# A change to a kernel

A Trainium2 kernel in Tile. Each change is traced through the code before it is run; then its result is given, and at the end why.

## The inputs

From the reference program:

~~~python
D_MODEL = 1024
BATCH = 1
SEQ = 2048
DEPTH = 1
HEAD_DIM = 64
N_ATTN_HEADS = 12
ATTN_WIDTH = N_ATTN_HEADS * HEAD_DIM
N_FOURIER_GROUPS = 4
FOURIER_GROUP_DIM = 64
FOURIER_WIDTH = N_FOURIER_GROUPS * FOURIER_GROUP_DIM
MIX_WIDTH = ATTN_WIDTH + FOURIER_WIDTH
IN_PROJ_WIDTH = 3 * ATTN_WIDTH + FOURIER_WIDTH
DILATED_PATTERNS = ((128, 1), (512, 4), (2048, 16))
N_REL_BUCKETS = 32
REL_MAX_DISTANCE = 1024
D_FF = 2816
CONV_WIDTH = 3
EPS = 1e-6
NEG_INF = -1e30
kernel_name = "hymba_dilated_fnet_convglu_block"
_first_inputs = setup_inputs
_narrow_inputs = setup_inputs
~~~

The reference program's inputs, by name, type and shape:

~~~text
x: float32 [1, 2048, 1024]
norm_mix_gain: float32 [1, 1024]
w_in: float32 [1, 1024, 2560]
attn_out_gain: float32 [1, 768]
rel_bias_table: float32 [32, 12]
fourier_w: float32 [1, 4, 64, 64]
fourier_b: float32 [1, 4, 64]
fourier_out_gain: float32 [1, 256]
w_out: float32 [1, 1024, 1024]
norm_ffn_gain: float32 [1, 1024]
w_gate: float32 [1, 1024, 2816]
w_val: float32 [1, 1024, 2816]
conv_w: float32 [1, 3, 2816]
conv_b: float32 [1, 2816]
w_down: float32 [1, 2816, 1024]
final_norm_gain: float32 [1024]
~~~

## The kernel

This version passes the check below. Parts that the changes do not touch are left out, as marked.

~~~python
import math
from contextlib import ExitStack
import numpy as np
import concourse.bass as bass
import concourse.tile as tile
import concourse.bass_isa as bass_isa
from concourse import mybir
F32 = mybir.dt.float32
F16 = mybir.dt.float16
BF16 = mybir.dt.bfloat16
I32 = mybir.dt.int32
AF = mybir.ActivationFunctionType
OP = mybir.AluOpType
AX = mybir.AxisListType.X
PSUM = bass.MemoryType.PSUM
DRAM = bass.MemoryType.DRAM
S = 2048
D = 1024
NH = 12
HD = 64
NP = NH // 2
KT = D // 128
# ... lines 23 to 25 left out
NF = DFF // 128
# ... lines 27 to 30 left out
RW = HD + 2
# ... lines 32 to 34 left out
def _shape_constants():
# ... lines 36 to 40 left out
    for b, (_, d) in enumerate(BRANCHES):
# ... lines 42 to 50 left out
                hot[bucket[u], b * 384 + u] = 1.0
            else:
                mask[0, b * 384 + u] = NEG
    r = np.arange(16)[:, None, None]
    i = np.arange(128)[None, :, None]
    s2 = np.arange(128)[None, None, :]
    ang = 2 * np.pi * (((r * s2) % 2048) / 2048 + ((s2 * i) % 128) / 128)
    tw = np.stack([np.cos(ang), np.sin(ang)]) * 2.0 ** 14
    hi = tw.astype(np.float16)
    lo = (tw - hi.astype(np.float64)).astype(np.float16)
    dft = np.stack([hi, lo], 0).transpose(3, 2, 1, 0, 4).copy()
    c = np.arange(64)
    a = 2 * np.pi * ((c[:, None] * c[None, :]) % 64) / 64
    ch = np.zeros((2, 128, 128), np.float32)
    for k, m in enumerate((np.cos(a), np.sin(a))):
        ch[k, :64, :64] = m
        ch[k, 64:, 64:] = m
    return {
        "c_hot": hot,
        "c_mask": mask,
        "c_dft": dft,
        "c_chan": ch.transpose(1, 0, 2).copy(),
        "c_eye": np.eye(128, dtype=np.float32),
    }
def sub(ap, off, dims):
    return bass.AP(tensor=ap.tensor, offset=ap.offset + off, ap=dims)
class Block:
    def __init__(self, tc, io, dbg=None, pairs=NP, stop=None):
        self.tc, self.nc, self.io = tc, tc.nc, io
        self.dbg = dbg or {}
# ... lines 81 to 90 stand in the diff
        s = sm.tile([128, n], F32, name=name + "_s")
        nc.vector.tensor_scalar(s.bitcast(I32), p.bitcast(I32), -1, (254 + up) << 23, op0=OP.mult, op1=OP.add)
        inv = sm.tile([128, n], F32, name=name + "_i")
        nc.vector.tensor_scalar(inv, p, 2.0 ** -up, None, op0=OP.mult)
        return s, inv
    def split(self, hi, lo, src, scale):
        nc = self.nc
        nc.scalar.activation(hi, src, AF.Copy, scale=scale)
        nc.vector.scalar_tensor_tensor(lo, src, scale, hi, op0=OP.mult, op1=OP.subtract)
    def split_w(self, hi, lo, src, scale):
        nc = self.nc
        nc.vector.tensor_scalar(src, src, scale, None, op0=OP.mult)
        nc.scalar.activation(hi, src, AF.Copy)
        nc.gpsimd.tensor_tensor(lo, src, hi, op=OP.subtract)
    def rstd(self, ss, dim, name, unit2=None):
        nc, sm = self.nc, self.small
        n = ss.shape[-1]
        v = sm.tile([128, n], F32, name=name + "_v")
        if unit2 is None:
            nc.vector.tensor_scalar(v, ss, 1.0 / dim, EPS, op0=OP.mult, op1=OP.add)
        else:
            nc.vector.tensor_scalar(v, ss, unit2, 1.0 / dim, op0=OP.mult, op1=OP.mult)
            nc.vector.tensor_scalar(v, v, EPS, None, op0=OP.add)
        y = sm.tile([128, n], F32, name=name + "_y")
        nc.scalar.activation(y, v, AF.Sqrt)
        r = sm.tile([128, n], F32, name=name + "_r")
        nc.vector.reciprocal(r, y)
        t = sm.tile([128, n], F32, name=name + "_t")
        nc.vector.tensor_tensor(t, r, v, op=OP.mult)
# ... lines 120 to 123 left out
    def rsqrt(self, r, v, name):
        nc, sm = self.nc, self.small
# ... lines 126 to 130 left out
        for _ in range(3):
# ... lines 132 to 148 left out
    def run(self):
        tc, nc, io = self.tc, self.nc, self.io
        with ExitStack() as ctx:
# ... lines 152 to 154 left out
            with self.pool("smK", 1) as self.small:
# ... lines 156 to 159 left out
            with ExitStack() as mid:
                ec = mid.enter_context
                self.wst = ec(self.pool("wst", 2))
                with self.pool("smA", 3) as self.small:
                    self.mixer()
                if self.stop in ("attn", "mixer"):
                    nc.sync.dma_start(self.out_ap, self.attn_d[:, :self.pairs * 128] if self.stop == "attn" else self.four_d)
                    self.wp.release()
                    return
                self.small = ec(self.pool("smB", 3))
                self.A0 = ec(self.pool("ga", 1)).tile([128, 7, 2, 4, 128], F16, name="A0")
                self.h2T = ec(self.pool("h2", 1)).tile([128, 2, KT, S], F16, name="h2T")
# ... lines 172 to 176 left out
            with self.pool("smD", 3) as self.small:
# ... lines 178 to 182 left out
    def consts(self):
# ... lines 184 to 194 left out
        with self.tc.tile_pool(name="psc", bufs=1, space=PSUM) as ps:
# ... lines 196 to 201 left out
        for j, (a, b) in enumerate(((R_MIX, R_ATT), (R_ATT, R_FOU), (R_FOU, R_FFN), (R_FFN, R_CW))):
            nc.vector.tensor_reduce(gm[:, j:j + 1], vec[:, a:b], axis=AX, op=OP.max, apply_absolute_value=True)
        s, self.gain_inv = self.pow2(gm, 9, "gain", 4)
        self.gs = c.tile([128, 24], F32, name="gs")
        self.ginv = c.tile([128, 4], F32, name="ginv")
        sm = c.tile([128, 4], F32, name="sm")
# ... lines 208 to 215 left out
    def load_w(self, src, col, width, row_w, kts, tag, up=13, split_pool=None, name=None):
        nc = self.nc
        st = self.wst.tile([128, kts, width], F32, name="wst_" + tag)
        nc.sync.dma_start(st, sub(src, col, [[row_w, 128], [128 * row_w, kts], [1, width]]))
        am = self.small.tile([128, 1], F32, name="am_" + tag)
        nc.vector.tensor_reduce(am, st.rearrange("p k n -> p (k n)"), axis=AX, op=OP.max, apply_absolute_value=True)
        s, inv = self.pow2(am, up, "w" + tag)
        w = split_pool.tile([128, 2, kts, width], F16, name=name or "w_" + tag)
        self.split_w(w[:, 0], w[:, 1], st, s[:, 0:1])
        return w, inv
    def to_T(self, rows_of, dst, kt0, kts, gcol, mk, n_t0, n_t):
        nc = self.nc
        for k in range(kts):
            t = mk()
            for j in range(n_t):
                nc.tensor.transpose(t[:, j * 128:(j + 1) * 128], rows_of[j][:, k * 128:(k + 1) * 128], self.eye)
            sl = slice(n_t0 * 128, (n_t0 + n_t) * 128)
            self.split(dst[:, 0, kt0 + k, sl], dst[:, 1, kt0 + k, sl], t[:, :n_t * 128],
                       self.gs[:, gcol + k:gcol + k + 1])
    def mixer(self):
        tc, nc, io = self.tc, self.nc, self.io
        self.v_d = self.dram.tile([S, NP, 2 * VW], F16, name="v_d")
        self.qk, self.al, self.G = {}, {}, None
        self.acc_d = [None] + [self.dram.tile([NP, S, 2 * RW], F32, name=f"acc_d{b}") for b in (1, 2)]
        with ExitStack() as ctx:
            ec = ctx.enter_context
            hT = tc.alloc_tile_pool(name="hT", bufs=1, side="right", reuse_waits="tile")
            self.hT = hT.tile([128, 2, KT, S], F16, name="hT")
            self.qkp = ec(self.pool("qkp", 1))
            with self.pool("pv", 1) as pv, self.pool("fu", 1) as fu, self.pool("psS", 1, PSUM) as self.ps:
                self.mm_bufs, self.fu = 8, fu
                wv = self.load_w(io["w_in"], 2 * AW, 256, IN_W, KT, "v", split_pool=pv)
                with self.pool("xr", 1, side="right") as xr:
                    self.x_chunk(xr, 0)
                    wf, finv = self.load_w(io["w_in"], 3 * AW, FW, IN_W, KT, "v", split_pool=xr, name="wf")
                    self.finv = self.const.tile([128, 1], F32, name="finv")
# ... lines 252 to 260 stand in the diff
                            self.x_chunk(xr, c)
                            self.values(pv, wv, 0, range(2 * c, 2 * c + 2))
                        self.fourier_in(wf, uT, c)
                        if c == 2:
                            self.channel_map(xr)
                        for _ in range(16):
                            next(qk)()
                with self.pool("bv", 1, side="right") as bv:
                    self.bias_vectors(bv)
                with self.pool("fg", 1, side="right") as fg:
                    v1 = self.v_units(pv, 1)
                    self.fourier(fg, uT, self.finv, v1)
                    for u in v1:
                        u()
                    self.out_weights(fg)
# ... lines 276 to 284 stand in the diff
            self.at = ec(self.pool("at", 1))
            self.ps = ec(self.pool("psA", 1, PSUM))
            self.mm_bufs = 2
            self.attention(hT)
    def mmtile(self):
        return self.ps.tile([128, 512], F32, name="mm", bufs=self.mm_bufs)
    def bias_vectors(self, bv):
        nc, io, c = self.nc, self.io, self.const
        if True:
            hot = bv.tile([32, 1152], F32, name="hot")
            nc.scalar.dma_start(hot, io["c_hot"])
            tab = bv.tile([32, NH], F32, name="tab")
            nc.scalar.dma_start(tab, io["rel_bias_table"])
            mk = bv.tile([NH, 1152], F32, name="mk")
            nc.scalar.dma_start(mk, sub(io["c_mask"], 0, [[0, NH], [1, 1152]]))
            out = bv.tile([NH, 1152], F32, name="bvo")
            for j in range(3):
                t = self.mmtile()
                sl = slice(j * 384, (j + 1) * 384)
                nc.tensor.matmul(t[:NH, :384], tab, hot[:, sl], start=True, stop=True)
                nc.vector.tensor_tensor(out[:, sl], t[:NH, :384], mk[:, sl], op=OP.add)
            one = self.dram.tile([NH, 1152], F32, name="bias_1")
            nc.scalar.dma_start(one, out)
            self.bias_1 = one
            self.bias_d = self.dram.tile([NP, 128, 6 * 384], F32, name="bias_d")
            self.spread_bias(0)
    def spread_bias(self, p):
        if p < self.pairs:
            self.dma(self.bias_d[p], sub(self.bias_1, p * 6 * 384, [[0, 128], [1, 6 * 384]]))
    def x_chunk(self, xr, c):
        nc, io = self.nc, self.io
        rows = []
        for j in range(4):
# ... lines 318 to 321 left out
            ss = self.small.tile([128, 1], F32, name="xss")
# ... lines 323 to 326 left out
        self.to_T(rows, self.hT, 0, KT, R_MIX, self.mmtile, 4 * c, 4)
    def v_units(self, pv, j):
        wv = self.load_w(self.io["w_in"], 2 * AW + 256 * j, 256, IN_W, KT, "v", split_pool=pv)
        for t2 in range(S // 256):
            yield lambda t2=t2: self.values(pv, wv, j, range(t2, t2 + 1))
    def values(self, pv, wv, j, t2s):
        nc, io, hT = self.nc, self.io, self.hT
        w, inv = wv
        if j not in self.v_inv:
            iv = self.const.tile([128, 1], F32, name=f"vinv{j}")
            nc.vector.tensor_scalar(iv, inv, self.ginv[:, 0:1], 2.0 ** 19, op0=OP.mult, op1=OP.mult)
            self.v_inv[j] = iv
        for t2 in t2s:
            o = self.mmtile()
            for a in range(2):
                tok = slice((2 * t2 + a) * 128, (2 * t2 + a + 1) * 128)
                for k in range(KT):
                    self.mm3(o[:, a * 256:(a + 1) * 256], hT[:, 0, k, tok], hT[:, 1, k, tok],
                             w[:, 0, k], w[:, 1, k], k == 0, k == KT - 1)
            v = pv.tile([128, 2, 4, VW], F16, name="vrow", bufs=2)
            nc.gpsimd.memset(v[:, :, :, HD:HD + 1], 1.0)
            nc.gpsimd.memset(v[:, :, :, VW - 1:VW], 0.0)
            for a in range(2):
                oa = o[:, a * 256:(a + 1) * 256].rearrange("p (h d) -> p h d", d=HD)
                self.split(v[:, a, :, 0:HD], v[:, a, :, HD + 1:VW - 1], oa, 2.0 ** -19)
            nc.sync.dma_start(sub(self.v_d, t2 * 256 * NP * 2 * VW + j * 4 * VW,
                                  [[NP * 2 * VW, 128], [128 * NP * 2 * VW, 2], [1, 4 * VW]]),
                              v.rearrange("p a h d -> p a (h d)"))
    def qk_load(self, p):
        st = self.wst.tile([128, 2, KT, 128], F32, name="wst_v")
# ... lines 357 to 367 stand in the diff
        t = al[:, 0:1]
        nc.vector.tensor_tensor(t, inv[:, 0:1], inv[:, 1:2], op=OP.mult)
        nc.vector.tensor_scalar(t, t, self.ginv[:, 0:1], 2.0 ** 38 / 8, op0=OP.mult, op1=OP.mult)
        nc.vector.tensor_scalar(t, t, self.ginv[:, 0:1], None, op0=OP.mult)
# ... lines 372 to 383 stand in the diff
        Kd = qp.tile([128, 2, S], F16, name="Kd", bufs=2)
        Kl = qp.tile([128, S], F16, name="Kl", bufs=2)
        self.qk[p] = (Tq, Kd, Kl)
        keep = {}
        def part(c, i, k):
            sl = slice(c * 512, (c + 1) * 512)
            if k == 0:
                keep["o"] = self.mmtile()
            o = keep["o"]
            self.mm3(o, w[:, i, 0, k], w[:, i, 1, k], hT[:, 0, k, sl], hT[:, 1, k, sl], k == 0, k == KT - 1)
            if k < KT - 1:
                return
            hi = qp.tile([128, 512], F16, name="qkh", bufs=2)
            lo = qp.tile([128, 512], F16, name="qkl", bufs=2) if i == 0 else Kl[:, sl]
            self.split(hi, lo, o, 2.0 ** -19)
            a, b = slice(0, 64), slice(64, 128)
            dst = Tq if i == 0 else Kd
            src = lo if i == 0 else hi
            def put():
                self.dma(dst[a, 0, sl], hi[a])
                self.dma(dst[b, 1, sl], hi[b])
                self.dma(dst[b, 0, sl], src[a])
                self.dma(dst[a, 1, sl], src[b])
            self.after(1, put)
        for c in range(S // 512):
            for i in range(2):
                for k in range(KT):
                    yield lambda c=c, i=i, k=k: part(c, i, k)
    def after(self, n, fn):
        if self.G is None:
            fn()
        else:
            self.timers.setdefault(self.G + n, []).append(fn)
    def load_bias(self, p, b):
        w, off = (256, 0) if b < 2 else (128, 64)
        t = self.at.tile([128, 2, w], F32, name=f"bias{b}", bufs=1 + b // 2)
        for h in range(2):
            base, pitch = p * 128 * 6 * 384 + (3 * h + b) * 384 + 127 + off, 6 * 384 - 1
            self.dma(t[:, h], sub(self.bias_d, base, [[pitch, 128], [1, w]]))
        self.bias[p, b] = t
    def scale_bias(self, p, b):
        self.nc.vector.tensor_scalar(self.bias[p, b], self.bias[p, b], self.al[p][:, 2:3], None, op0=OP.mult)
    def v_blocks(self, p, b):
        d = BRANCHES[b][1]
        v = self.vb[p, b] = self.at.tile([128, 16, 2, VW], F16, name="vb", bufs=2)
        n = S // d // 128
        row = NP * 2 * VW
        for r in range(d) if n > 1 else [0]:
            dims = [[d * row, 128], [128 * d * row, n] if n > 1 else [row, 16], [1, 2 * VW]]
            cnt = n if n > 1 else 16
            self.dma(v[:, r * n:r * n + cnt].rearrange("p n h d -> p n (h d)"),
                     sub(self.v_d, p * 2 * VW + r * row, dims))
    def order(self, p):
        return (2, 1, 0) if p + 1 == self.pairs else (0, 1, 2)
    def plan(self, p):
        at = lambda n, fn: self.timers.setdefault(40 * p + n, []).append(fn)
        n = p + 1
        last = n == self.pairs
        if not last:
            at(0, lambda: self.spread_bias(n))
            for b, load, scale in ((0, 18, 32), (2, 22, 33), (1, 34, 46)):
# ... lines 445 to 453 stand in the diff
            if nxt[0] < self.pairs:
                at(g + 4, lambda nxt=nxt: self.v_blocks(*nxt))
            g += 8 if b == 2 else 16
        if p:
            for q4, load, mix in ((0, 3, 8), (1, 4, 13), (2, 14, 18), (3, 19, 23)):
# ... lines 459 to 470 stand in the diff
        self.timers, self.pipe, self.R0, self.Ro, self.bias, self.vb = {}, [], {}, {}, {}, {}
        self.v_blocks(0, self.order(0)[0])
        for b in range(3):
            self.load_bias(0, b)
            self.scale_bias(0, b)
        self.G = 0
        for p in range(self.pairs):
            self.plan(p)
            fill = self.qk_units(p + 1) if p + 1 < self.pairs else self.fourier
            count = 0
            for b in self.order(p):
                for R, groups, fin in self.batches(p, b):
# ... lines 483 to 490 stand in the diff
                        if p + 2 == self.pairs and count == 36:
                            assert next(fill, None) is None
                            hT.release()
                            self.wp = tc.alloc_tile_pool(name="wp", bufs=1, side="right", reuse_waits="tile")
                            self.fourier = self.fourier_out()
        us = list(self.fourier)
        for _ in range(4):
            for fn in self.timers.pop(self.G, []):
                fn()
            self.step(None, None, us)
            us = []
            self.G += 1
        assert not self.timers
        self.G = None
        self.in_order(i0)
    def batches(self, p, b):
        at = self.at
        if b == 0:
            for q4 in range(4):
                R = at.tile([128, 4, 2, RW], F32, name="R0", bufs=7)
                groups = []
                for g in range(2):
                    m = 4 * q4 + 2 * g - 1
                    tiles = [(1, 0, m if m >= 0 else "edge"), (1, 0, m + 1)]
                    groups += [(tiles, h, 2 * g, g == 1 and h == 1) for h in range(2)]
                self.R0[p, q4] = R
                yield R, groups, None
        elif b == 1:
            for rho in range(4):
                R = at.tile([128, 4, 2, RW], F32, name="R", bufs=3)
# ... lines 521 to 524 left out
                yield R, groups, lambda R=R, rho=rho: self.rows_dma(R, self.acc_d[1], p * S * 2 * RW, 2 * RW, 4, rho,
                                                                    0, slice(0, 3), 3, out=True)
        else:
            for g in range(4):
                R = at.tile([128, 4, 2, RW], F32, name="R", bufs=3)
                tiles = [(16, 4 * g + j, None) for j in range(4)]
                yield R, [(tiles, h, 0, h == 1) for h in range(2)], lambda R=R, g=g: self.dma(
                    sub(self.acc_d[2], p * S * 2 * RW + 4 * g * 2 * RW, [[16 * 2 * RW, 128], [1, 4 * 2 * RW]]),
                    R.rearrange("p t h r -> p (t h r)"))
    def step(self, stages, fin, units):
        self.pipe.append((stages, fin))
        old = self.pipe[-3][0] if len(self.pipe) > 2 else None
        if old:
            old[2]()
        if stages:
            stages[0]()
        if old:
            old[3]()
        for u in units[:1]:
            u()
        if stages:
            stages[1]()
        if len(self.pipe) > 3:
            st, fin = self.pipe.pop(0)
            if st:
                st[4]()
            if fin:
                fin()
        for u in units[1:]:
            u()
    def others(self, p, q4):
        out = self.Ro[p, q4] = []
        for b in (1, 2):
            o = self.at.tile([128, 4, 2, RW], F32, name=f"Ro{b}", bufs=2)
# ... lines 559 to 565 stand in the diff
            self.after(put, store)
        else:
            store()
    def rows0(self, q4):
        return (0, slice(1, 4), 0) if q4 == 0 else (4 * q4 - 1, slice(0, 4), None)
    def rows_dma(self, R, dst, base, row, d, r, m0, full, edge, out=False, w=None):
        w = w or row
        L = S // d
        parts = [(slice(0, 128), full, [[d * row, 128], [128 * d * row, full.stop - full.start], [1, w]],
                  (64 + 128 * m0) * d + r)]
        if edge is not None:
            e = slice(edge, edge + 1)
            parts += [(slice(0, 64), e, [[d * row, 64], [1, w]], r),
                      (slice(64, 128), e, [[d * row, 64], [1, w]], (L - 64) * d + r)]
        for pp, tt, dims, tok in parts:
            v = R[pp, tt]
            v = v.rearrange("p t h r -> p t (h r)") if len(dims) == 3 else v.rearrange("p t h r -> p (t h r)")
            m = sub(dst, base + tok * row, dims)
            if out:
                self.dma(m, v)
            else:
                self.dma(v, m)
    def group(self, p, h, b, tiles, R, t0):
        nc, at, ps = self.nc, self.at, self.ps
        d = BRANCHES[b][1]
        L = S // d
        nk = L // 128
        hs = slice(h * 64, h * 64 + 64)
        def seq(r, j0, n):
            return slice(r + j0 * d, r + (j0 + n - 1) * d + 1, d)
        plan, o = [], 0
        for (_, r, m) in tiles:
# ... lines 598 to 613 left out
        def scores():
            s_ps = ps.tile([128, 512], F32, name="s", bufs=2)
            for (o, wd, _, pieces) in plan:
                for (pp, qs, ks, _) in pieces:
                    nc.tensor.matmul(s_ps[pp, o:o + wd], Tq[:, h, qs], Kd[:, h, ks], start=True, stop=False)
                    nc.tensor.matmul(s_ps[pp, o:o + wd], Tq[hs, h, qs], Kl[hs, ks], start=False, stop=True)
            s_sb = at.tile([128, 512], F32, name="s_sb", bufs=4)
            for j, (o, wd, bc, _) in enumerate(plan):
                nm = R[:, t0 + j, h, RW - 1:RW]
                nc.vector.tensor_tensor_reduce(s_sb[:, o:o + wd], s_ps[:, o:o + wd], bias[:, h, bc:bc + wd],
                                               alpha[:, 1:2], 3.0e38, OP.add, OP.min, nm)
            keep["p"] = s_sb
        def expo():
            s_sb = keep["p"]
            for j, (o, wd, _, _) in enumerate(plan):
                nm = R[:, t0 + j, h, RW - 1:RW]
                nc.scalar.activation(s_sb[:, o:o + wd], s_sb[:, o:o + wd], AF.Exp, scale=-1.0, bias=nm)
        def turn():
            pt = ps.tile([128, 512], F32, name="pt", bufs=2)
            for o in range(0, tot, 128):
                nc.tensor.transpose(pt[:, o:o + 128], keep["p"][:, o:o + 128], self.eye)
            pT = at.tile([128, 2, 512], F16, name="pT", bufs=2)
            nc.scalar.activation(pT[:, 0, :tot], pt[:, :tot], AF.Copy, scale=2.0 ** 14)
            keep["pt"], keep["pT"] = pt, pT
        def rest():
            pt, pT = keep["pt"], keep["pT"]
            nc.vector.scalar_tensor_tensor(pT[:, 1, :tot], pt[:, :tot], 2.0 ** 14, pT[:, 0, :tot],
                                           op0=OP.mult, op1=OP.subtract)
        def sums():
            pT = keep["pT"]
            for j0 in range(0, len(plan), 2):
                av = ps.tile([128, 512], F32, name="av", bufs=2)
                for j in range(2):
                    o, wd, _, pieces = plan[j0 + j]
                    a = j * (HD + 1)
                    for (pp, _, _, blocks) in pieces:
                        for i, n in enumerate(blocks):
                            c = slice(o + i * 128 + pp.start, o + i * 128 + pp.stop)
                            d = av[pp, a:a + HD + 1]
                            self.mm3(d, pT[:, 0, c], pT[:, 1, c], vb[:, n, h, :HD + 1], vb[:, n, h, HD + 1:],
                                     i == 0, i == len(blocks) - 1)
# ... lines 655 to 664 stand in the diff
        e = sm.tile([128, 3, 8], F32, name="mg_e")
# ... lines 666 to 671 stand in the diff
        nc.vector.tensor_tensor(el[:, 0], el[:, 0], el[:, 1], op=OP.add)
        nc.vector.tensor_tensor(el[:, 0], el[:, 0], el[:, 2], op=OP.add)
        rc = sm.tile([128, 8], F32, name="mg_r")
        nc.vector.reciprocal(rc, el[:, 0])
        nc.vector.tensor_scalar(rc, rc, self.v_inv[p // 2], None, op0=OP.mult)
        nc.vector.tensor_tensor(e, e, rc[:, None, :].to_broadcast([128, 3, 8]), op=OP.mult)
        m = at.tile([128, 8, HD], F32, name="mo", bufs=2)
        for i in range(3):
            dst = m if i == 0 else V[i][:, :, :HD]
            eng.tensor_tensor(dst, V[i][:, :, :HD], e[:, i, :, None].to_broadcast([128, 8, HD]), op=OP.mult)
            if i:
                eng.tensor_tensor(m, m, dst, op=OP.add)
        return m
    def fourier_in(self, wf, uT, c):
        sl = slice(c * 512, (c + 1) * 512)
        for j in range(2):
            o = self.mmtile()
            for k in range(KT):
                js = slice(j * 128, (j + 1) * 128)
                self.mm3(o, wf[:, 0, k, js], wf[:, 1, k, js], self.hT[:, 0, k, sl], self.hT[:, 1, k, sl],
                         k == 0, k == KT - 1)
            self.split(uT[j][:, 0, sl], uT[j][:, 1, sl], o, 2.0 ** -19)
    def channel_map(self, xr):
        nc, io, sm = self.nc, self.io, self.small
        ch = xr.tile([128, 2, 128], F32, name="ch")
        nc.sync.dma_start(ch, io["c_chan"])
        wb = xr.tile([128, 2, 128], F32, name="wb")
        nc.gpsimd.memset(wb, 0.0)
        for g in range(4):
# ... lines 701 to 703 left out
        for j in range(2):
            o = self.mmtile()
# ... lines 706 to 708 left out
        am = sm.tile([128, 1], F32, name="am_f")
        nc.vector.tensor_reduce(am, cwf.rearrange("p a b n -> p (a b n)"), axis=AX, op=OP.max, apply_absolute_value=True)
        s, cinv = self.pow2(am, 13, "wf")
        cw = self.fu.tile([128, 2, 2, 2, 128], F16, name="cw")
# ... lines 713 to 715 left out
    def fourier(self, fp, uT, inv, fill):
        nc, io, sm = self.nc, self.io, self.small
# ... lines 718 to 720 left out
        nc.vector.tensor_tensor(kp, inv, cinv, op=OP.mult)
# ... lines 722 to 727 left out
        X = [G[:, r] for r in range(9)]
        Y = [None] + [G[:, 8 + r] for r in range(1, 8)]
        def residue(r, n):
            tw = fp.tile([128, 2, 2, 128], F16, name="tw", bufs=2)
            nc.scalar.dma_start(tw, io["c_dft"][:, r])
            o = self.mmtile()
# ... lines 734 to 737 left out
            z = fp.tile([128, 2, 768], F16, name="z", bufs=2)
            self.split(z[:, 0, 256:], z[:, 1, 256:], o, 2.0 ** -20)
            nc.vector.tensor_scalar(z[:, :, :256], z[:, :, 512:], -1.0, None, op0=OP.mult)
            g = self.mmtile()
# ... lines 742 to 744 left out
        A, B = OP.add, OP.subtract
        tt = nc.vector.tensor_tensor
        for r in range(8):
            u = next(fill, None)
            if u:
                u()
            if r == 0:
                nc.scalar.activation(X[0], residue(0, 256)[:, :256], AF.Copy)
                nc.scalar.activation(X[8], residue(8, 256)[:, :256], AF.Copy)
# ... lines 754 to 756 left out
            nc.scalar.activation(m, g, AF.Copy)
# ... lines 758 to 761 left out
    def dft16(self, fp, X, Y):
# ... lines 763 to 766 left out
        A, B, M = OP.add, OP.subtract, OP.mult
# ... lines 768 to 784 left out
        def put(s1, u, v, op):
# ... lines 786 to 788 left out
        def ends(s1, C, Sn):
            put(s1, C, Sn, B)
            put(16 - s1, C, Sn, A)
# ... lines 792 to 796 left out
        put(0, E[0], e, A)
        put(8, E[0], e, B)
# ... lines 799 to 835 left out
    def out_weights(self, fp):
        nc, io, sm = self.nc, self.io, self.small
        self.wo_d = self.dram.tile([128, 2, KT, D], F16, name="wo_d")
        self.wo_c = self.const.tile([128, 2], F32, name="wo_c")
        for n in range(2):
            st, am = [], sm.tile([128, 2], F32, name="am_o")
            for i in range(2):
                t = self.wst.tile([128, KT, 256], F32, name="wst_v")
                nc.sync.dma_start(t, sub(io["w_out"], n * 512 + i * 256, [[D, 128], [128 * D, KT], [1, 256]]))
                nc.vector.tensor_reduce(am[:, i:i + 1], t.rearrange("p k n -> p (k n)"), axis=AX, op=OP.max,
                                        apply_absolute_value=True)
                st.append(t)
            nc.vector.tensor_tensor(am[:, 0:1], am[:, 0:1], am[:, 1:2], op=OP.max)
            s, inv = self.pow2(am[:, 0:1], 13, "wo")
            nc.vector.tensor_scalar(self.wo_c[:, n:n + 1], inv, self.ginv[:, 1:2], None, op0=OP.mult)
            for i in range(2):
                w = fp.tile([128, 2, KT, 256], F16, name="wo_s")
                self.split_w(w[:, 0], w[:, 1], st[i], s[:, 0:1])
                for x in range(2):
                    nc.sync.dma_start(self.wo_d[:, x, :, n * 512 + i * 256:n * 512 + (i + 1) * 256], w[:, x])
    def fourier_out(self):
        nc, io, sm = self.nc, self.io, self.small
        w = self.qkp.tile([128, 2, 2, KT, 128], F16, name="wqk").rearrange("p x i k n -> p x i (k n)")
# ... lines 859 to 862 left out
        def load(g, i):
# ... lines 864 to 881 left out
        def turn(c, k):
            if not mT:
                mT.extend(self.qkp.tile([128, 2, S], F16, name=n, bufs=2) for n in ("Tq", "Kd"))
            t = self.mmtile()
# ... lines 886 to 890 left out
        def x_load(i):
            xs[i] = self.wst.tile([128, KT, 256], F32, name="wst_v").rearrange("p (j k) n -> p j (k n)", j=2)
            self.dma(xs[i], sub(io["x"], 2 * i * 128 * D, [[D, 128], [128 * D, 2], [1, D]]))
        def part(t, n):
# ... lines 895 to 898 left out
            o = self.mmtile()
# ... lines 900 to 903 left out
            if n:
                e = self.wp.tile([128, AW], F32, name="fo", bufs=2)[:, :512]
                nc.scalar.activation(e, o, AF.Copy, scale=self.wo_c[:, n:n + 1])
# ... lines 907 to 909 left out
            if n == 1 and t % 2 == 1:
                self.after(1, lambda: self.dma(sub(self.x2_d, (t - 1) * 128 * D, [[D, 128], [128 * D, 2], [1, D]]),
                                               xs[t // 2]))
        for i in range(4):
            load(0, i)
        yield lambda: norm(0)
        for c in range(4):
            if c == 2:
                yield lambda: norm(1)
                self.wo = self.wp.tile([128, 2, 6, D], F16, name="wo")
# ... lines 920 to 925 left out
            if c == 1:
                for i in range(4):
                    load(1, i)
# ... lines 929 to 934 left out
    def load_rows(self, c):
        self.rows[c] = [self.wp.tile([128, AW], F32, name="mrow", bufs=4) for _ in range(4)]
        for j in range(4):
            self.tok_dma(self.rows[c][j], 4 * c + j, self.attn_d, AW)
    def turn_rows(self, c, mk):
        nc, sm, rows = self.nc, self.small, self.rows[c]
        ss = sm.tile([128, 4], F32, name="mss")
        for j in range(4):
            sq = self.wp.tile([128, AW], F32, name="fo", bufs=2)
            nc.scalar.activation(sq, rows[j], AF.Square, accum_out=ss[:, j:j + 1])
        nc.vector.tensor_scalar(ss, ss, 1.0 / AW, EPS, op0=OP.mult, op1=OP.add)
        r = sm.tile([128, 4], F32, name="mrs")
        self.rsqrt(r, ss, "mrs")
        for j in range(4):
            nc.vector.tensor_scalar(rows[j], rows[j], r[:, j:j + 1], None, op0=OP.mult)
        self.mTs[c] = self.wp.tile([128, 2, 6, 512], F16, name="mT", bufs=2)
        self.to_T(rows, self.mTs[c], 0, 6, R_ATT, mk, 0, 4)
    def out_proj(self):
        tc, nc, io, sm = self.tc, self.nc, self.io, self.small
        with ExitStack() as ctx:
# ... lines 955 to 978 left out
            def turned(c):
                for k in range(KT):
# ... lines 981 to 990 left out
            for c in range(n):
                project(c, 0)
                if c + 1 < n:
                    self.turn_rows(c + 1, mk)
                if c + 2 < n:
                    self.load_rows(c + 2)
# ... lines 997 to 1005 left out
    def glu(self):
# ... lines 1007 to 1013 left out
        with ExitStack() as ctx:
            ec = ctx.enter_context
            T = ec(self.pool("T", 1, side="right")).tile([128, 3, 2, 4, H], F16, name="T")
# ... lines 1017 to 1020 left out
            self.A1 = gp.tile([128, 7, 2, 4, 128], F16, name="A1")
            W = [self.W0, self.glu_weights(1, False)]
# ... lines 1023 to 1030 left out
            A, inv = W[0]
# ... lines 1032 to 1043 left out
            for j in range(NF):
                if j:
                    gt, val = [go.tile([128, S], F32, name=n) for n in ("gt", "val")]
                else:
                    for n, d in (("X", gt[:, :H]), ("Y", gt[:, H:]), ("Z", val[:, :H]), ("W", val[:, H:])):
                        nc.scalar.activation(d, bank[n], AF.Copy)
                if j:
                    A, inv = W[j % 2]
                    bank = {n: ps.tile([128, H], F32, name=n) for n in "XYZW"}
                    p1 = ga.tile([128, H], F32, name="p1")
                    add, sub_ = OP.add, OP.subtract
# ... lines 1055 to 1057 left out
                    nc.scalar.activation(p1, bank["X"], AF.Copy)
# ... lines 1059 to 1065 left out
                    nc.scalar.activation(gt[:, :H], bank["X"], AF.Copy)
# ... lines 1067 to 1073 left out
                self.glu_act(ga, j, gt, val, inv)
                self.down_scale(gp, j)
    def h_sums(self, tt, B):
# ... lines 1077 to 1079 left out
        A_, S_ = OP.add, OP.subtract
# ... lines 1081 to 1088 left out
        def out(dst, t, eng):
            nc.scalar.activation(dst[0], t, AF.Copy)
            eng(dst[1], t, dst[0], op=S_)
# ... lines 1092 to 1102 left out
    def glu_weights(self, j, plain):
        nc, io, sm = self.nc, self.io, self.small
        f = self.wst.tile([128, KT, 256], F32, name="wst_v").rearrange("p (s k) n -> p s (k n)", s=4)
# ... lines 1106 to 1108 left out
        am = sm.tile([128, 2], F32, name="am_g")
        for i in range(2):
            nc.vector.tensor_reduce(am[:, i:i + 1], f[:, 2 * i:2 * i + 2].rearrange("p s n -> p (s n)"), axis=AX,
                                    op=OP.max, apply_absolute_value=True)
        s, inv = self.pow2(am, 12, "wg", 2)
        nc.vector.tensor_scalar(inv, inv, self.ginv[:, 3:4], None, op0=OP.mult)
        for i in range(2):
            nc.vector.tensor_scalar(f[:, 2 * i:2 * i + 2], f[:, 2 * i:2 * i + 2], s[:, i:i + 1], None, op0=OP.mult)
        A = (self.A1 if j % 2 else self.A0)
        if plain:
            self.parts(A[:, :4], f)
        else:
            g = self.wst.tile([128, KT, 256], F32, name="wst_v").rearrange("p (s k) n -> p s (k n)", s=4)
            tt = nc.vector.tensor_tensor
            tt(g[:, 0], f[:, 3], f[:, 2], op=OP.add)
            tt(g[:, 1], g[:, 0], f[:, 0], op=OP.subtract)
            tt(g[:, 2], f[:, 0], f[:, 3], op=OP.subtract)
            tt(g[:, 3], f[:, 1], g[:, 1], op=OP.subtract)
            self.parts(A[:, :3], f[:, :3])
            self.parts(A[:, 3:], g)
        return A, inv
    def parts(self, dst, src):
        hi, lo = [dst[:, :, x].rearrange("p s k n -> p s (k n)") for x in range(2)]
        self.nc.scalar.activation(hi, src, AF.Copy)
        self.nc.gpsimd.tensor_tensor(lo, src, hi, op=OP.subtract)
    def glu_act(self, go, j, gt, val, inv):
        nc, sm = self.nc, self.small
        cw = sm.tile([128, 3], F32, name="cw3")
        nc.vector.tensor_scalar(cw, self.vec[:, R_CW + j:R_CB:NF], inv[:, 0:1], None, op0=OP.mult)
# ... lines 1138 to 1143 left out
        for x in (1, 0):
            hs = slice(x * S // 2, (x + 1) * S // 2)
            stt(val[:, hs], val[:, hs], inv[:, 1:2], t[:, hs], op0=OP.mult, op1=OP.mult)
            nc.vector.tensor_reduce(self.a_max[:, x, j:j + 1], val[:, hs], axis=AX, op=OP.max, apply_absolute_value=True)
            nc.sync.dma_start(self.a_d[j][:, hs], val[:, hs])
    def down_scale(self, gp, j):
        nc = self.nc
        st = gp.tile([128, D], F32, name="dws")
        nc.sync.dma_start(st, sub(self.io["w_down"], j * 128 * D, [[D, 128], [1, D]]))
        am = self.small.tile([128, 1], F32, name="am_d")
        nc.vector.tensor_reduce(am, st, axis=AX, op=OP.max, apply_absolute_value=True)
        s, inv = self.pow2(am, 13, "wd")
        nc.vector.tensor_copy(self.winv[:, j:j + 1], inv)
        nc.vector.tensor_copy(self.wscl[:, j:j + 1], s)
    def down(self):
        tc, nc, io, sm = self.tc, self.nc, self.io, self.small
        with ExitStack() as ctx:
# ... lines 1161 to 1166 left out
            am = self.a_max[:, 0]
            nc.vector.tensor_tensor(am, am, self.a_max[:, 1], op=OP.max)
            _, ap = self.pow2(am, 0, "amx", NF)
            nc.vector.tensor_tensor(ap, ap, winv, op=OP.mult)
            top = sm.tile([128, 1], F32, name="a_top")
            nc.vector.tensor_reduce(top, ap, axis=AX, op=OP.max)
# ... lines 1173 to 1177 left out
            for c in range(S // 512):
                sl = slice(c * 512, (c + 1) * 512)
                o = [ps.tile([128, 512], F32, name=f"d{i}") for i in range(8)]
                for k in range(NF):
                    at = dp.tile([128, 512], F32, name="at", bufs=6)
                    nc.sync.dma_start(at, self.a_d[k][:, sl])
                    if c == 0:
                        st = dp.tile([128, D], F32, name="dst", bufs=3)
                        nc.scalar.dma_start(st, sub(io["w_down"], k * 128 * D, [[D, 128], [1, D]]))
                        w[k] = dp.tile([128, 2, D], F16, name=f"wd{k}")
                        self.split(w[k][:, 0], w[k][:, 1], st, self.wscl[:, k:k + 1])
                    aT = dp.tile([128, 2, 512], F16, name="aT", bufs=4)
                    self.split(aT[:, 0], aT[:, 1], at, sa[:, k:k + 1])
# ... lines 1191 to 1223 left out
~~~

## The check

Each version is built for the chip and then run in the instruction-level simulator with its race detector on. The run must end, and the outputs must be finite and agree with the reference within bounds. A version can fail by a data race, a semaphore race, a deadlock, NaN or inf, wrong values, a read of memory that it has not written, or a refusal by the build. The simulator fills memory that was never written with NaN and refuses most reads of bytes that still belong to an earlier tile. Tile gives a tile its slot at its first write; tiles of one tag take their slots in the order in which the code first writes them, while other ready work may be reordered; a deadlock over slots is found when the kernel is built.

## Change 1, to the kernel above

~~~diff
--- before.py
+++ after.py
@@ -81,10 +81,13 @@
         self.pairs = pairs
         self.stop = stop
         self.v_inv = {}
-    def pow2(self, amax, up, name, n=1):
+    def all_max(self, amax, name, n=1):
+        t = self.small.tile([128, n], F32, name=name + "_a")
+        self.nc.gpsimd.partition_all_reduce(t, amax, 128, bass_isa.ReduceOp.absmax)
+        return t
+    def pow2(self, amax, up, name, n=1, reduced=False):
         nc, sm = self.nc, self.small
-        t = sm.tile([128, n], F32, name=name + "_a")
-        nc.gpsimd.partition_all_reduce(t, amax, 128, bass_isa.ReduceOp.absmax)
+        t = amax if reduced else self.all_max(amax, name, n)
         nc.vector.tensor_scalar(t, t, 2.0 ** -90, 2.0 ** 90, op0=OP.max, op1=OP.min)
         p = sm.tile([128, n], F32, name=name + "_p")
         nc.vector.tensor_scalar(p.bitcast(I32), t.bitcast(I32), 0x7F800000, None, op0=OP.bitwise_and)
@@ -252,9 +255,7 @@
                     nc.vector.tensor_copy(self.finv, finv)
                     uT = [fu.tile([128, 2, S], F16, name=f"uT{j}") for j in range(2)]
                     self.values(pv, wv, 0, range(0, 2))
-                    self.qk_load(0)
-                    self.qk_scale(0)
-                    self.qk_split(0)
+                    self.qk_weights(0)
                     qk = self.qk_units(0)
                     for c in range(4):
                         if c:
@@ -276,9 +277,7 @@
                     for u in self.v_units(pv, 2):
                         u()
                     if self.pairs > 1:
-                        self.qk_load(1)
-                        self.qk_scale(1)
-                        self.qk_split(1)
+                        self.qk_weights(1)
             if self.stop == "mixer":
                 self.wp = hT
                 return
@@ -357,11 +356,16 @@
         for i in range(2):
             self.dma(st[:, i], sub(self.io["w_in"], i * AW + p * 128, [[IN_W, 128], [128 * IN_W, KT], [1, 128]]))
         self.qk_w = st
+    def qk_max(self, i):
+        if i == 0:
+            self.qk_m = self.small.tile([128, 2], F32, name="am_qk")
+        self.nc.vector.tensor_reduce(self.qk_m[:, i:i + 1], self.qk_w[:, i].rearrange("p k n -> p (k n)"), axis=AX, op=OP.max,
+                                     apply_absolute_value=True)
+        if i:
+            self.qk_m = self.all_max(self.qk_m, "wqk", 2)
     def qk_scale(self, p):
         nc, st = self.nc, self.qk_w
-        am = self.small.tile([128, 2], F32, name="am_qk")
-        nc.vector.tensor_reduce(am, st.rearrange("p i k n -> p i (k n)"), axis=AX, op=OP.max, apply_absolute_value=True)
-        s, inv = self.pow2(am, 13, "wqk", 2)
+        s, inv = self.pow2(self.qk_m, 13, "wqk", 2, reduced=True)
         for i in range(2):
             nc.vector.tensor_scalar(st[:, i], st[:, i], s[:, i:i + 1], None, op0=OP.mult)
         al = self.small.tile([128, 4], F32, name="alpha")
@@ -372,12 +376,19 @@
         nc.vector.tensor_scalar(al[:, 1:2], t, -1.0, None, op0=OP.mult)
         nc.vector.tensor_scalar(al[:, 2:3].bitcast(I32), t.bitcast(I32), -1, 254 << 23, op0=OP.mult, op1=OP.add)
         self.al[p] = al
-    def qk_split(self, p):
-        w = self.qkp.tile([128, 2, 2, KT, 128], F16, name="wqk")
+    def qk_split(self, i):
+        if i == 0:
+            self.wqk = self.qkp.tile([128, 2, 2, KT, 128], F16, name="wqk")
+        w = self.wqk[:, i]
+        self.nc.scalar.activation(w[:, 0], self.qk_w[:, i], AF.Copy)
+        self.nc.gpsimd.tensor_tensor(w[:, 1], self.qk_w[:, i], w[:, 0], op=OP.subtract)
+    def qk_weights(self, p):
+        self.qk_load(p)
         for i in range(2):
-            self.nc.scalar.activation(w[:, i, 0], self.qk_w[:, i], AF.Copy)
-            self.nc.gpsimd.tensor_tensor(w[:, i, 1], self.qk_w[:, i], w[:, i, 0], op=OP.subtract)
-        self.wqk = w
+            self.qk_max(i)
+        self.qk_scale(p)
+        for i in range(2):
+            self.qk_split(i)
     def qk_units(self, p):
         nc, qp, hT, w = self.nc, self.qkp, self.hT, self.wqk
         Tq = qp.tile([128, 2, S], F16, name="Tq", bufs=2)
@@ -445,9 +456,12 @@
                 at(load, lambda b=b: self.load_bias(n, b))
                 at(scale, lambda b=b: self.scale_bias(n, b))
         if n + 1 < self.pairs:
-            at(4, lambda: self.qk_load(n + 1))
-            at(14, lambda: self.qk_scale(n + 1))
-            at(35, lambda: self.qk_split(n + 1))
+            at(6, lambda: self.qk_load(n + 1))
+            at(20, lambda: self.qk_max(0))
+            at(22, lambda: self.qk_max(1))
+            at(29, lambda: self.qk_scale(n + 1))
+            for i in range(2):
+                at(40 + i, lambda i=i: self.qk_split(i))
         g = 0
         for i, b in enumerate(self.order(p)):
             nxt = (p, self.order(p)[i + 1]) if i < 2 else (n, self.order(n)[0])
@@ -459,12 +473,18 @@
                 at(load, lambda q4=q4: self.others(p - 1, q4))
                 at(mix, lambda q4=q4: self.mix(p - 1, q4, self.nc.gpsimd, 4))
         if last:
-            for q4, load, mix, put in ((0, 27, 31, 3), (1, 28, 35, 3), (2, 32, 39, 3), (3, 36, 43, 0)):
+            for q4, load, mix, put in ((0, 27, 31, 2), (1, 28, 35, 2), (2, 32, 39, 2), (3, 36, 43, 0)):
                 at(load, lambda q4=q4: self.others(p, q4))
                 at(mix, lambda q4=q4, put=put: self.mix(p, q4, self.nc.gpsimd if put else self.nc.vector, put))
-            at(35, lambda: self.load_rows(0))
-            at(39, lambda: self.turn_rows(0, self.mmtile))
-            at(42, lambda: self.load_rows(1))
+            at(36, lambda: self.load_rows(0))
+            at(40, lambda: self.turn_rows(0, self.mmtile))
+            at(43, lambda: self.load_rows(1))
+    def share(self, p, n):
+        if p + 1 == self.pairs:
+            return 1 + (n % 8 == 7)
+        if p + 2 == self.pairs:
+            return 2 * (n > 1)
+        return 0 if n < 3 else 1 if n >= 32 else 2
     def attention(self, hT):
         nc, tc = self.nc, self.tc
         i0 = len(nc.cur_bb.bb.instructions)
@@ -483,8 +503,7 @@
                     for tiles, h, t0, done in groups:
                         for fn in self.timers.pop(self.G, []):
                             fn()
-                        n = 2 if p + 1 < self.pairs or count % 8 == 7 else 1
-                        us = [u for u in (next(fill, None) for _ in range(n)) if u] if count else []
+                        us = [u for u in (next(fill, None) for _ in range(self.share(p, count))) if u]
                         self.step(self.group(p, h, b, tiles, R, t0), fin if done else None, us)
                         self.G += 1
                         count += 1
@@ -559,7 +578,14 @@
             self.rows_dma(o, self.acc_d[b], p * S * 2 * RW, 2 * RW, 1, 0, *self.rows0(q4))
             out.append(o)
     def mix(self, p, q4, eng, put):
-        m = self.merge(p, q4, [self.R0.pop((p, q4))] + self.Ro.pop((p, q4)), eng)
+        Rs = [self.R0.pop((p, q4))] + self.Ro.pop((p, q4))
+        e = self.weigh(Rs)
+        if put:
+            self.after(1, lambda: self.mixed(p, q4, Rs, e, eng, put))
+        else:
+            self.mixed(p, q4, Rs, e, eng, put)
+    def mixed(self, p, q4, Rs, e, eng, put):
+        m = self.merge(p, Rs, e, eng)
         store = lambda: self.rows_dma(m.rearrange("p (t h) r -> p t h r", h=2), self.attn_d, p * 128, AW, 1, 0,
                                       *self.rows0(q4), out=True, w=128)
         if put:
@@ -655,10 +681,9 @@
                 nc.scalar.activation(R[:, t0 + j0:t0 + j0 + 2, h, :HD + 1],
                                      av[:, :2 * (HD + 1)].rearrange("p (j v) -> p j v", j=2), AF.Copy)
         return scores, expo, turn, rest, sums
-    def merge(self, p, q4, Rs, eng):
-        nc, at, sm = self.nc, self.at, self.small
-        V = [R.rearrange("p t h r -> p (t h) r") for R in Rs]
-        nm = [v[:, :, RW - 1] for v in V]
+    def weigh(self, Rs):
+        nc, sm = self.nc, self.small
+        nm = [R.rearrange("p t h r -> p (t h) r")[:, :, RW - 1] for R in Rs]
         mn = sm.tile([128, 8], F32, name="mn")
         nc.vector.tensor_tensor(mn, nm[0], nm[1], op=OP.min)
         nc.vector.tensor_tensor(mn, mn, nm[2], op=OP.min)
@@ -666,6 +691,10 @@
         for i in range(3):
             nc.vector.tensor_tensor(e[:, i], mn, nm[i], op=OP.subtract)
         nc.scalar.activation(e, e, AF.Exp)
+        return e
+    def merge(self, p, Rs, e, eng):
+        nc, at, sm = self.nc, self.at, self.small
+        V = [R.rearrange("p t h r -> p (t h) r") for R in Rs]
         el = sm.tile([128, 3, 8], F32, name="mg_l")
         for i in range(3):
             nc.vector.tensor_tensor(el[:, i], e[:, i], V[i][:, :, HD], op=OP.mult)
~~~

### Trace

1. The hunks, in the order of the diff.
   - `pow2` splits into `all_max` (tag `<name>_a`) plus the rest. With `reduced=True` it clamps the caller's tile in place.
   - `mixer` calls `qk_weights` twice in place of load, scale and split.
   - `qk_max(i)` fills column i of `am_qk`; i=1 also reduces over partitions into `wqk_a`.
   - `qk_split(i)` fills half i of the single-buffer tile `wqk`.
   - `plan` moves load/scale/split from 4/14/35 to 6/(20,22)/29/(40,41).
   - The last pair's `put` goes from 3 to 2. `load_rows(0)`, `turn_rows(0)` and `load_rows(1)` move to 36/40/43.
   - `share` sets how many fill units each group takes.
   - `mix` now runs `weigh` (tags `mn`, `mg_e`) and defers `merge` by one group when `put` is nonzero. This touches `R0`, `Ro1`, `Ro2` and `mo`.

2. `qk_max` and `qk_scale`. The reduces run at 20 and 22 on `self.qk_w`, loaded at 6. Both columns of `am_qk` are written before `all_max` reads them. `qk_m` then names `wqk_a`, [128, 2], the shape `pow2(..., 2, reduced=True)` expects. The clamp is elementwise in place, in SBUF on Vector. The next `qk_max(0)` comes 40 groups later. Per column the maxima equal the former joint reduce, so the values stay.

3. Does `al` arrive late? `qk_scale(p+2)` now runs at 29 of pair p. Its first consumer is `scale_bias(p+2, ·)` at 32 of pair p+1. Three `alpha` slots hold pairs p, p+1 and p+2; the slot reused belongs to p-1, whose scores all come earlier.

4. `qk_split` at 40 and 41 lands on groups 0 and 1 of pair p+1. `qk_units(p+2)` is a generator, so `w = self.wqk` is read at its first `next`. `share` gives zero for n<3, or for n<2 when `p + 2 == self.pairs`. First `next` is therefore at n=3, or n=2 in pair 4, after both halves are emitted. `qk_w` is replaced only at 46, after the splits.

5. Is `wqk` (bufs 1) free by then? There are 4·2·8 = 64 units. For pairs 0 to 3, n=3..31 takes 29·2 = 58, and n=32..37 takes the other 6. The last matmul is at n=37 and its `put` at 38, before the group 40 split and before the scores of pair p+1. `wqk`, `Tq`, `Kd` and `Kl` are complete in time.

6. Pair 4 asserts an empty fill at count 36. n=2..33 takes 32·2 = 64, and n=34 and 35 find None. The assertion holds and `hT.release()` follows every read. The last splits run at 160 and 161, before `fourier_out` takes tag `wqk` in pair 5 at n=0. Taking a unit at n=0 there brings the loads and `norm(0)` forward by one group, with `wp` already allocated at count 36 of pair 4.

7. Deferred merge, ordinary pairs: mixes at 8, 13, 18, 23, merges at 9, 14, 19, 24. `R0` has 7 slots; R0[p,3] is first written at 12 and needs R0[p-1,0], last read at 9. `Ro` loads are at 3, 4, 14, 19 with 2 slots. The load at 14 needs the merge of 9 and the load at 19 needs the merge of 14; both are emitted earlier. `mo` stores fall at 13, 18, 23, 28, each before the second following merge.

8. Last pair: loads at 27, 28, 32, 36; mixes at 31, 35, 39, 43; merges at 32, 36, 40, 43. Does `others(5, 2)` at 32 find a slot? The list for group 232 receives `others` from `plan`, while the merge of q4=0 is appended by `after(1, ...)` at 231, so it stands after. The third `Ro1` and `Ro2` are thus first written in code before the last reads of the first. Group 236 repeats it with q4=3 against q4=1. Formerly mixes at 31 and 35 preceded loads at 32 and 36.

9. Does that close a cycle? The new load waits for the release of `Ro(0)`, which waits for merge(0). Merge(0) needs `e` (weighed at 31), the old `Ro` data (loaded at 27), `R0[5,0]` and a `mo` slot. The older `mo` tiles were stored at 23 and 28. None of these needs the new load. Through separate queues the load merely stalls until merge(0) ends. If `self.dma` issued from Pool, and `in_order` holds Pool in code order, the load would stand in front of merge(0)'s `eng.tensor_tensor` on Pool and wait for it for ever. The bodies of `dma` and `in_order` are left out. The printed lines do not show Pool as issuer, so no cycle is demonstrated.

10. The same question at 236: `others(5, 3)`, `load_rows(0)`, then merge(1). Merge(1) takes the `mo` slot of (4,3), stored at 28; the other `mo` tile, q4=0, was stored at 234. It needs neither load. Again this is a stall, not a shown cycle.

11. Are sums complete when weighed and merged? Group n's `sums` runs at n+3. R0[5,0] ends at group 27, so its sums come at 30, before 31. R0[5,3] ends at 39, so 42, before 43. `weigh` reads only the `RW - 1` column, written by scores, and `merge` reads column HD and the rows later still. `mg_e` has 3 slots and at most one waits.

12. Stores to `attn_d` in the last pair: 32+2=34, 36+2=38, 40+2=42, then 43 at once, the former times. `load_rows(0)` at 36 still falls between stores 34 and 38, as 35 did. `tok_dma`'s body is left out, but the set of earlier stores is the same. `load_rows(1)` at 43 follows 38 and also 42. `mrow` has 4 slots; `turn_rows(0)` at 40 reads the first four before 43 refills them.

13. The tail runs G = 240..243, so timers at 43 fire and `mix(q4=3)` with put 0 finishes there, leaving nothing for `assert not self.timers`. Any remaining fill units would run at 240, with their `after(1)` at 241.

14. Weighing: data flow, unit counts and the tags in ordinary pairs close. The riskiest new access is the third `Ro1`/`Ro2` load at 232 (and 236), placed ahead of the merge that frees its slot. What closes it is that `self.after(1, lambda: self.mixed(...))` runs work that depends on nothing from that load. A hang remains possible only if the unseen DMA helper shares Pool's ordered stream. The forecast is a pass.

Verdict before the run: it passes the check (chance of passing: 69 in 100).

### Result

The version passed the check.

## Why change 1 passed

A near version produced NaN or inf:

~~~text
NonfiniteError: attn_d_112 has 8192 nan elements, 16.666666666666664%
~~~

From that version to this one:

~~~diff
--- before.py
+++ after.py
@@ -474,10 +474,10 @@
                 at(mix, lambda q4=q4: self.mix(p - 1, q4, self.nc.gpsimd, 4))
         if last:
-            for q4, load, mix, put in ((0, 27, 31, 3), (1, 28, 35, 3), (2, 32, 39, 3), (3, 36, 43, 0)):
+            for q4, load, mix, put in ((0, 27, 31, 2), (1, 28, 35, 2), (2, 32, 39, 2), (3, 36, 43, 0)):
                 at(load, lambda q4=q4: self.others(p, q4))
                 at(mix, lambda q4=q4, put=put: self.mix(p, q4, self.nc.gpsimd if put else self.nc.vector, put))
-            at(35, lambda: self.load_rows(0))
-            at(39, lambda: self.turn_rows(0, self.mmtile))
-            at(42, lambda: self.load_rows(1))
+            at(36, lambda: self.load_rows(0))
+            at(40, lambda: self.turn_rows(0, self.mmtile))
+            at(43, lambda: self.load_rows(1))
     def share(self, p, n):
         if p + 1 == self.pairs:
~~~

The change defers the merge by one group through `self.after(1, lambda: self.mixed(...))`, and the store is set `put` groups after that. The weak place is the last pair, where `load_rows(0)` reads `attn_d` back.

Here the q4=0 mix runs at 31, the merge at 32 and the store at 32+2 = 34. `load_rows(0)` runs at 36, after it.

In the near version `put` is 3, so the store falls at 32+3 = 35, the same group as `load_rows(0)`. `plan` put the load in that list when the pair began. `after` appends the store only at 32, so the load is emitted first. Tile derives dependencies from the order in which the code issues accesses, so nothing makes the load wait. It reads last-pair columns never written, which the simulator fills with NaN.

The message fits. 8192 elements being one sixth gives 49152 = 64 × 768, of which 64 × 128 are NaN. 128 of 768 columns is one head pair of six, and 64 rows match the edge half in `rows_dma`. The exact DMA is likely, since `tok_dma` is left out. The original had 31+3 = 34 before 35. The deciding rule comes from the code and the check's statement about unwritten memory.

On a chip. No chip run of this version is shown, and a pass in the simulator leaves that open.

The trace in hindsight. The forecast was right. Step 12 decided it: it recomputes the stores as 34, 38, 42 and 43 and finds `load_rows(0)` at 36 after 34. It does not ask what a `put` left at 3 would do, nor note the list order within a group, though step 8 uses that order for `others`. Step 12 rests on the left-out `tok_dma`, and steps 9, 10 and 14 on the left-out `dma` and `in_order`. The result settles their doubt: the build found no slot cycle from the third `Ro1`/`Ro2` load at 232 or the one at 236. Step 14 ranked that load as riskiest, while the near version broke at the store and `load_rows(0)` of step 12.

To carry over. When a producing step in a timer-driven schedule is deferred by a group, recompute the group of its DRAM store and of the load that reads it back, and where both share a group check which entered the list first.
